# A change to a kernel

A Trainium2 kernel in raw Bass. Each change is traced through the code before it is run; then its result is given, and at the end why.

## The inputs

From the reference program:

~~~python
D_MODEL = 1024
BATCH = 1
SEQ = 1024
DEPTH = 2
SSM_HEADS = 16
SSM_HEAD_DIM = 64
SSM_INNER = SSM_HEADS * SSM_HEAD_DIM
SSM_GROUPS = 2
SSM_STATE = 128
SSM_CONV = 5
SSM_CHUNK = 128
SSM_XBC = SSM_INNER + 2 * SSM_GROUPS * SSM_STATE
POOL_WIDTH = D_MODEL
POOL_WINDOWS = (2, 4, 8, 16)
POOL_GROUP = POOL_WIDTH // len(POOL_WINDOWS)
EVEN_IN = SSM_INNER + SSM_XBC + 2 * SSM_HEADS + POOL_WIDTH
EVEN_MIX = SSM_INNER + POOL_WIDTH
ATT_HEADS = 8
ATT_HEAD_DIM = 64
ATT_BLOCK = 128
REL_BUCKETS = 32
REL_MAX_DIST = 128
FF = 2816
FF_CONV = 3
EPS = 1e-6
N_EVEN = (DEPTH + 1) // 2
N_ODD = DEPTH // 2
kernel_name = 'hybrid_ssd_pool_diffattn_encoder'
~~~

The reference program's inputs, by name, type and shape:

~~~text
x: float32 [1, 1024, 1024]
c: float32 [1, 1024]
norm_g: float32 [2, 4, 1024]
w_ada: float32 [2, 1024, 6144]
b_ada: float32 [2, 6144]
e_w_in: float32 [1, 1024, 3616]
e_conv_w: float32 [1, 5, 1536]
e_conv_b: float32 [1, 1536]
e_dt_bias: float32 [1, 2, 16]
e_a_log: float32 [1, 2, 16]
e_d_skip: float32 [1, 16]
e_ssm_norm: float32 [1, 1024]
e_pool_w: float32 [1, 4, 256, 256]
e_pool_scale: float32 [1, 1024]
e_w_out: float32 [1, 2048, 1024]
o_w_qkv: float32 [1, 1024, 3072]
o_lam_q1: float32 [1, 64]
o_lam_k1: float32 [1, 64]
o_lam_q2: float32 [1, 64]
o_lam_k2: float32 [1, 64]
o_subln: float32 [1, 128]
o_w_o: float32 [1, 1024, 1024]
rel_table: float32 [32, 8]
f_w_up: float32 [2, 1024, 5632]
f_conv_w: float32 [2, 3, 2816]
f_conv_b: float32 [2, 2816]
f_w_down: float32 [2, 2816, 1024]
~~~

## The kernel

This version passes the check below. Parts that the changes do not touch are left out, as marked.

~~~python
from contextlib import ExitStack, contextmanager
import numpy as np
import concourse.bass as bass
from concourse import mybir
P = 128
SEQ = 1024
D = 1024
KT = D // P
CH = SEQ // P
HALF = 512
SSM_HEADS, SSM_HEAD_DIM, SSM_GROUPS, SSM_STATE = 16, 64, 2, 128
HPG = SSM_HEADS // SSM_GROUPS
# ... lines 13 to 27 left out
P_BADA, P_C, P_SSMN, P_PSC, P_SUBLN = 0, 96, 104, 112, 120
# ... lines 29 to 39 left out
    def __init__(self, sem, unit=1):
        self.sem, self.unit, self.n, self.i, self.per = sem, unit, 0, None, 0
    def at(self, back=0):
        v = (self.n - back) * self.unit
        return v if self.i is None else v + self.i * (self.per * self.unit)
# ... lines 45 to 58 left out
def build(nc, io, out, stop="end", dbg=None):
    ctx = ExitStack()
    with ctx:
        base = (nc.sbuf_base + 31) // 32 * 32
        KB = 1024
        def at(name, kb, shape, dt=F32):
            return nc.alloc_sbuf_tensor_at(name, shape, dt, offset=base + int(kb * KB))
        def sem(name):
            return ctx.enter_context(nc.semaphore(name))
# ... lines 68 to 73 left out
        AR = 120
# ... lines 75 to 110 left out
        pG = ctx.enter_context(nc.psum_tensor("psum_gemm", [P, 2, 1024], F32))
        pM = ctx.enter_context(nc.psum_tensor("psum_misc", [P, 2, 1024], F32))
# ... lines 113 to 142 left out
        s_small = sem("dve_small_done")
# ... lines 144 to 159 left out
        def split_hi(act, u0, i=0):
# ... lines 161 to 164 left out
            act.activation(w_hi[:, s], w_raw[:, s], ACT.Copy).then_inc(s_hi, 1)
        def split_lo(dve, u0, i=0):
            s = u0 % 2
            dve.wait_ge(s_hi, u0 + 1 + 2 * i)
            dve.tensor_tensor(w_lo[:, s], w_raw[:, s], w_hi[:, s].bitcast(F32), ALU.subtract).then_inc(s_lo, 1)
        def gemm_tile(pe, u0, ps, nk=KT, cw=P, m=0, rh=None, rl=None, k_wait=None, ks=None):
            s = u0 % 2
            for k in ks or range(nk):
# ... lines 173 to 176 left out
                for n in range(2):
                    o, c = ps[:, n * HALF:(n + 1) * HALF], slice(n * HALF, (n + 1) * HALF)
                    pe.matmul(o, wh, rh[:, k, c], start=(k == 0), stop=False)
                    pe.matmul(o, wh, rl[:, k, c], start=False, stop=False)
                for n in range(2):
                    o, c = ps[:, n * HALF:(n + 1) * HALF], slice(n * HALF, (n + 1) * HALF)
# ... lines 183 to 203 left out
        def o_square_dve(dve, e, k):
# ... lines 205 to 207 left out
            dve.tensor_tensor(sq_sum[:], sq_sum[:], sq[:, k % 2], ALU.add).then_inc(s_addV, 1)
# ... lines 209 to 212 left out
        def add_squares(eng, e, dst, src, added):
            eng.wait_ge(s_sq, KT * e + max(dst, src) + 1)
            eng.tensor_tensor(O[:, dst], O[:, dst], O[:, src], ALU.add).then_inc(added, 1)
        def sums_pe(pe, tile, first=True, last=True):
            for c in range(CH):
                mm = pe.matmul(pM[:, 1, c:c + 1], tile[:, c * P:(c + 1) * P], ones[:, 0:1],
                               start=(first and c == 0), stop=last, skip_group_check=True)
# ... lines 220 to 223 left out
        def rows_pe(pe, e):
            pe.wait_ge(s_rs, e + 1)
            for c in range(CH):
                last = pe.matmul(pM[:, rows_slot(e), c * P:(c + 1) * P], rs[:, c:c + 1].to_broadcast([P, P]), ident[:],
                                 start=True, stop=True)
            last.then_inc(s_R, 1)
        def std_act(act, e):
            act.wait_ge(s_squ, e + 1)
            act.activation(std[:, 0:8], pM[:, 1, 0:8], ACT.Sqrt, bias=eps[:, 0:1], scale=1.0 / D).then_inc(s_std, 1)
# ... lines 233 to 245 left out
        def residual(who, eng, e, g):
# ... lines 247 to 262 left out
            elif who == "dve":
                rstd_dve(eng, e)
                for k in scale_dve(eng, e, O, g):
                    if k not in RES_POOL:
                        eng.wait_ge(s_t1, KT * e + k + 1)
                        eng.tensor_tensor(X[:, k], X[:, k], O[:, k], ALU.add).then_inc(s_resV, 1)
# ... lines 269 to 275 left out
            else:
                for k in RES_POOL:
                    eng.wait_ge(s_t1, KT * e + k + 1)
                    eng.tensor_tensor(X[:, k], X[:, k], O[:, k], ALU.add).then_inc(s_resP, 1)
                    if k == 0 and not last:
                        add_squares(eng, e + 1, 0, 1, s_addP)
        def norm(who, eng, e, src, a, b, between=None):
            between = between or (lambda eng: None)
            n = splits[e]
            def lo(k, done):
# ... lines 286 to 288 left out
                if b and who == "dve":
                    i = eng.scalar_tensor_tensor(Hl[:, k], O[:, k], b(k), Hh[:, k].bitcast(F32), ALU.add, ALU.subtract)
                else:
                    i = eng.tensor_tensor(Hl[:, k], O[:, k], Hh[:, k].bitcast(F32), ALU.subtract)
# ... lines 293 to 296 left out
            elif who == "act":
                std_act(eng, e)
                between(eng)
                for k in range(KT):
# ... lines 301 to 306 left out
                    else:
                        eng.activation(Hh[:, k], O[:, k], ACT.Copy).then_inc(s_nh, 1)
# ... lines 309 to 352 left out
        def ada_dve(dve, b):
            w = ada_src(dve, b)
            n = 7 * (ada_owner(b)[1] - 1)
            for k in range(KT):
# ... lines 357 to 363 left out
                elif k < KT - 1:
                    dve.scalar_tensor_tensor(w[:, 0], w[:, k], c, w[:, 0], ALU.mult, ALU.add).then_inc(s_avc, 1)
                else:
                    dve.scalar_tensor_tensor(ada_r[b % 2][:], w[:, k], c, w[:, 0], ALU.mult, ALU.add).then_inc(s_adaV, 1)
        def ada_pool(pool, b, i=0, per=0):
            w = ada_src(pool, b, i, per)
            n = 3 * (ada_owner(b)[1] - 1) + 3 * per * i
            c = cs_c[:].rearrange("p (k o) -> p k o", o=1).to_broadcast([P, KT, 256])
            pool.tensor_tensor(w, w, c, ALU.mult).then_inc(s_apc, 1)
            pool.wait_ge(s_apc, n + 1)
            pool.tensor_tensor(w[:, 0:4], w[:, 0:4], w[:, 4:8], ALU.add).then_inc(s_apc, 1)
            pool.wait_ge(s_apc, n + 2)
            pool.tensor_tensor(w[:, 0:2], w[:, 0:2], w[:, 2:4], ALU.add).then_inc(s_apc, 1)
# ... lines 377 to 379 left out
            pool.tensor_tensor(ada_r[b % 2][:], w[:, 0], w[:, 1], ALU.add).then_inc(s_adaP, 1)
# ... lines 381 to 415 left out
        def sp_program(sp):
# ... lines 417 to 433 left out
            for n in range(2):
                sp.dma_start(xin[:, :, n * HALF:(n + 1) * HALF],
                             io["x"][0].rearrange("(c p) d -> p c d", p=P)[:, :, n * HALF:(n + 1) * HALF]
# ... lines 437 to 451 left out
            sp.dma_start(edge[:], io["pool_edge"].rearrange("(o g) e -> o g e", o=1).to_broadcast([P, 4, 16])
# ... lines 453 to 511 left out
        def setup_pool(pool):
# ... lines 513 to 525 left out
            pool.wait_ge(s_small, 1)
        PR = (121, 124, 122, 66)
        def setup_pe(pe):
# ... lines 529 to 546 left out
            for n in range(4):
                pe.matmul(pG[0:8, n // 2, (n % 2) * HALF:(n % 2) * HALF + HALF], relt[:], onehot[:, n * HALF:(n + 1) * HALF],
# ... lines 549 to 557 left out
        def setup_dve(dve):
# ... lines 559 to 573 left out
            dve.scalar_tensor_tensor(nlam[:, 0:1], nlam[:, 2:3], -LAM_INIT, nlam[:, 1:2], ALU.add, ALU.subtract
# ... lines 575 to 578 left out
            for n in range(4):
                dve.wait_ge(s_f, n + 2)
                dve.tensor_copy(frow[:, n * HALF:(n + 1) * HALF], pG[0:8, n // 2, (n % 2) * HALF:(n % 2) * HALF + HALF]
# ... lines 582 to 588 left out
        def first_mods_dve(dve):
# ... lines 590 to 598 left out
            dve.tensor_tensor(mods[:, 0:16], pM[:, 1, 512:528], par[:, 0, 0:16], ALU.add).then_inc(s_mods, 1)
            dve.wait_ge(s_mods, 1)
            scale_coef(dve, 0, 0)
            dve.wait_ge(s_small, 1)
        def scale_coef(dve, layer, half):
            m = mods[:, layer * 48 + half * 24 + 8:layer * 48 + half * 24 + 16]
            g = par[:, 1, P_NG + layer * 32 + half * 16:P_NG + layer * 32 + half * 16 + 8]
            dve.scalar_tensor_tensor(coef[:, layer * 4 + half * 2], m, 1.0, g, ALU.add, ALU.mult).then_inc(s_small, 1)
        def gate_coef(dve, layer, half):
            m = mods[:, layer * 48 + half * 24 + 16:layer * 48 + half * 24 + 24]
            g = par[:, 1, P_NG + layer * 32 + half * 16 + 8:P_NG + layer * 32 + half * 16 + 16]
            dve.tensor_tensor(coef[:, layer * 4 + half * 2 + 1], m, g, ALU.mult).then_inc(s_small, 1)
# ... lines 611 to 613 left out
        def inproj_pe(pe):
# ... lines 615 to 618 left out
            def pool_product(n):
                pe.wait_ge(s_pg, 2 * (n + 1))
                g = 3 - n
                for m in range(2):
                    for n in range(2):
# ... lines 624 to 626 left out
                        for k in range(2):
                            last = pe.matmul(pM[:, (q % 3) // 2, (q % 3) % 2 * HALF:(q % 3) % 2 * HALF + HALF],
                                             pool_w[:, 2 * g + k, m * P:(m + 1) * P],
                                             pg[:, k, n * HALF:(n + 1) * HALF], start=(k == 0), stop=(k == 1))
# ... lines 631 to 662 left out
        def inproj_act(act):
            act.wait_ge(s_used, 1)
            act.activation(dt_row[96:128, :], pG[96:128, 0, :], ACT.Copy).then_inc(s_evin[0], 1)
            split_hi(act, 2)
            def yp_evac(q):
# ... lines 668 to 671 left out
                act.activation(ca[:, m, n * HALF:(n + 1) * HALF],
                               pM[:, (q % 3) // 2, (q % 3) % 2 * HALF:(q % 3) % 2 * HALF + HALF], ACT.Copy,
                               scale=par[:, 0, P_PSC + 2 * g + m:P_PSC + 2 * g + m + 1]).then_inc(s_ype, 1)
            act.wait_ge(s_init, 4)
            for j in range(8):
# ... lines 677 to 680 left out
                act.activation(up[:, j % 2, 8:8 + SEQ], pG[:, u % 2], ACT.Copy).then_inc(s_evin[u % 2], 1)
# ... lines 682 to 687 left out
            with act.Fori(0, 6) as i:
                for s in range(2):
                    u = U_XS + s
                    act.wait_ge(s_used, u + 1 + 2 * i)
                    act.activation(cp[:, s, 2:2 + SEQ], pG[:, u % 2], ACT.Copy).then_inc(s_evin[u % 2], 1)
# ... lines 693 to 704 left out
        def inproj_dve(dve):
# ... lines 706 to 715 left out
            for j in range(8):
# ... lines 717 to 729 left out
                dve.scalar_tensor_tensor(pg[:, s], w[:, s, 8:8 + SEQ], 1.0 / POOL_WINDOWS[g],
                                         up[:, s, 8:8 + SEQ], ALU.mult, ALU.subtract).then_inc(s_pg, 1)
# ... lines 732 to 735 left out
            with loop(dve, 6, ((ch, 8),)) as i:
                for s in range(2):
                    u = U_XS + s
                    dve.wait_ge(s_evin[u % 2], u // 2 + 1 + i)
                    for k in range(5):
                        w = par[:, 1, ds(P_CW + k * 12 + s + 2 * i, 1)]
                        o, x_ = ca[:, s], cp[:, s, k:k + SEQ]
                        if k == 0:
                            dve.tensor_scalar(o, x_, w, par[:, 2, ds(P_CB + s + 2 * i, 1)], ALU.mult, ALU.add
                                              ).then_inc(s_cch, 1)
                        else:
                            dve.wait_ge(s_cch, ch.next())
                            dve.scalar_tensor_tensor(o, x_, w, o, ALU.mult, ALU.add
# ... lines 749 to 755 left out
            dve.tensor_tensor(mods[:, 16:96], pM[:, 1, 528:608], par[:, 0, 16:96], ALU.add).then_inc(s_mods, 1)
# ... lines 757 to 762 left out
        def inproj_pool(pool):
# ... lines 764 to 770 left out
            for j in range(8):
# ... lines 772 to 775 left out
                for lv, (src, dst, off, lo, hi) in enumerate(((up, ta, None, 1, 1040), (ta, tb, 1, 2, 1039),
# ... lines 777 to 781 left out
                    pool.tensor_tensor(dst[:, s, lo:hi], src[:, s, l:l + n], src[:, s, r:r + n], ALU.add
# ... lines 783 to 809 left out
        def split_O_act(act, n):
            for k in range(KT):
                if k in (0, LOAD_A):
                    act.wait_ge(s_ypl[k > 0], 16 * (n + 1))
                act.activation(Hh[:, k], O[:, k], ACT.Copy).then_inc(s_oh, 1)
        def split_O_dve(dve, n):
            for k in range(KT):
                dve.wait_ge(s_oh, KT * n + k + 1)
                dve.tensor_tensor(Hl[:, k], O[:, k], Hh[:, k].bitcast(F32), ALU.subtract).then_inc(s_ol, 1)
# ... lines 819 to 832 left out
        def outb_act(act):
            split_O_act(act, 0)
            act.wait_ge(s_ol, KT)
            for j in range(8):
# ... lines 837 to 839 left out
                act.activation(O[:, j % 2], pG[:, j % 2], ACT.Copy).then_inc(s_evb, 1)
# ... lines 841 to 844 left out
                split_lo(dve, U_OUTB + j + 2)
        def outb_pool(pool):
            load_tiles(pool, O, yp_dram)
            for j in range(8):
                pool.wait_ge(s_evb, j + 1)
                pool.dma_start(acc_dram[j], O[:, j % 2]).then_inc(s_accs[j % 2], 16)
            for s in range(2):
                pool.wait_ge(s_accs[s], 64)
        xS = at("x_S", 32, [P, CH, 1024])
        yS = at("y_S", 64, [P, CH, 1024])
        BS = at("B_S", AR + 48, [P, CH, 256])
        Gm = at("G_scores", AR + 56, [P, 2, SEQ])
        tri = at("tri", AR + 64, [P, 2, P])
        mask = at("mask", AR + 65, [P, 2, P])
        maskR = at("mask_r", AR + 66, [P, 2, P], F32R)
        identR = at("ident_r", AR + 67, [P, P], F32R)
        T2 = at("cs_rows", AR + 68, [64, SEQ], F32R)
        csb = at("exp_bias", AR + 72, [P, CH, 32])
        dtT = at("dt_T", AR + 73, [32, SEQ])
        sel = at("sel", AR + 77, [64, 32])
        selR = at("sel_r", AR + 77.25, [64, 32], F32R)
        dskip = at("d_skip", AR + 77.5, [P, 16])
        dtb = at("dt_bias", AR + 77.625, [P, 32])
        alog = at("a_log", AR + 77.75, [P, 32])
        dtS = at("dt_S", AR + 78, [P, CH, 32])
        offE = at("off_decay", AR + 79, [P, CH, 32])
        wS = at("state_weight", AR + 80, [P, CH, 32])
        dec = at("chunk_decay", AR + 81, [P, CH, 32])
        sp_ = at("softplus", AR, [P, 8, 256])
        aS = at("a_S", AR + 8, [P, CH, 32])
        csS = at("cs_S", AR + 9, [P, CH, 32])
        totS = at("tot_S", AR + 10, [P, CH, 32])
        arg = at("exp_args", AR + 11, [P, 2, CH, 32])
        w0 = at("w0", AR + 13, [P, CH, 32])
        E_ = at("decays", AR, [P, 2, 2, SEQ])
        W_ = at("chunk_weights", AR + 16, [P, 2, SEQ])
        xw = at("x_w", AR, [P, 2, 1024])
        tmp = at("off_tmp", AR + 8, [P, 2, 1024])
# ... lines 883 to 889 stand in the diff
                                           sem("cs_rows_lo"))
        s_dif, s_exp, s_M, s_xd, s_y, s_yev = ([sem("diff0"), sem("diff1")], sem("exp_done"), sem("weights_done"),
                                               sem("forward_dt"), sem("y_done"), sem("y_evacuated"))
        s_sum = sem("directions_added")
        s_xw, s_Sp, s_st, s_off, s_tmp, s_yacc = ([sem("xw0"), sem("xw1")], [sem("S0"), sem("S1")],
                                                  [sem("st0"), sem("st1")], [sem("off0"), sem("off1")],
                                                  [sem("offtmp0"), sem("offtmp1")], sem("y_accumulated"))
        s_std2 = [sem("st_decayed0"), sem("st_decayed1")]
        s_yt, s_yz = sem("y_transposed"), sem("y_gated")
        s_acl = sem("acc_loaded")
        s_eva = sem("outa_evacuated")
        NC_CONST = 14
        def ssd1_pool(pool):
            pool.dma_start(dtT[:], dt_dram).then_inc(s_sdl, 16)
            pool.dma_start(dskip[:], io["e_d_skip"].to_broadcast([P, 16])).then_inc(s_sdl, 16)
            pool.dma_start(dtb[:], io["e_dt_bias"].rearrange("a b c -> a (b c)").to_broadcast([P, 32])).then_inc(s_sdl, 16)
            pool.dma_start(alog[:], io["e_a_log"].rearrange("a b c -> a (b c)").to_broadcast([P, 32])).then_inc(s_sdl, 16)
            pool.memset(tri[:], 1.0).then_inc(s_sc, 1)
            pool.memset(mask[:], 0.0).then_inc(s_sc, 1)
            pool.memset(sel[:], 0.0).then_inc(s_sc, 1)
            pool.wait_ge(s_sc, 3)
            for d in range(2):
                pool.affine_select(out=tri[:, d], in_=tri[:, d], compare_op=ALU.is_ge, fill=0.0, base=-d,
                                   pattern=[[1, P]], channel_multiplier=-1).then_inc(s_sc, 1)
            for d, sg in ((0, 1), (1, -1)):
                pool.affine_select(out=mask[:, d], in_=mask[:, d], compare_op=ALU.is_ge, fill=MASKED, base=0,
                                   pattern=[[sg, P]], channel_multiplier=-sg).then_inc(s_sc, 1)
            n = 7
            for half in range(2):
                for d in range(2):
                    pool.wait_ge(s_sc, n)
                    pool.affine_select(out=sel[:, 16 * d:16 * d + 16], in_=sel[:, 16 * d:16 * d + 16],
                                       compare_op=ALU.not_equal, fill=1.0 - 2.0 * d, base=-16 * d - 32 * half,
                                       pattern=[[-1, 16]], channel_multiplier=1).then_inc(s_sc, 1)
                    n += 1
            pool.wait_ge(s_sc, n)
            pool.tensor_copy(maskR[:], mask[:]).then_inc(s_sc, 1)
            pool.tensor_copy(identR[:], ident[:]).then_inc(s_sc, 1)
            pool.tensor_copy(selR[:], sel[:]).then_inc(s_sc, 1)
            assert n + 3 == NC_CONST
            pool.wait_ge(s_sdl, 64)
        def ssd1_pe(pe):
            for c in range(CH):
                s = c % 2
                if c >= 2:
                    pe.wait_ge(s_xsc[s], c // 2)
                for j in range(KT):
                    last = pe.transpose(pG[:, s, j * P:(j + 1) * P], xbc[:, j, c * P:(c + 1) * P], ident[:])
                last.then_inc(s_xst[s], 1)
            for c in range(CH):
                for g in range(2):
                    o = (c % 4) * 256 + g * P
                    last = pe.transpose(pM[:, c // 4, o:o + P], xbc[:, 8 + g, c * P:(c + 1) * P], ident[:])
            last.then_inc(s_bt, 1)
            pe.wait_ge(s_bc, 2)
            for g in range(2):
                for c in range(CH):
                    cc = slice(c * P, (c + 1) * P)
                    last = pe.matmul(pM[:, g, cc], xbc[:, 8 + g, cc], xbc[:, 10 + g, cc], start=True, stop=True)
                last.then_inc(s_bt, 1)
            pe.wait_ge(s_xsc[0], 4)
            pe.wait_ge(s_sdl, 64)
            for c in range(CH):
                last = pe.transpose(pG[:, 0, c * 32:(c + 1) * 32], dtT[:, c * P:(c + 1) * P], ident[0:32, 0:32])
            last.then_inc(s_bt, 1)
        def ssd1_act(act):
            for c in range(0, CH, 2):
                act.wait_ge(s_xst[0], c // 2 + 1)
# ... lines 958 to 964 stand in the diff
                dve.tensor_copy(xS[:, c], pG[:, 1]).then_inc(s_xsc[1], 1)
            dve.wait_ge(s_bt, 1)
            for h in range(2):
                dve.tensor_copy(BS[:, 4 * h:4 * h + 4].rearrange("p c n -> p (c n)"), pM[:, h]).then_inc(s_bc, 1)
        def ssd2_dve(dve):
            n = [0]
            def then(ins):
                ins.then_inc(s_sp, 1)
                n[0] += 1
                dve.wait_ge(s_sp, n[0])
            v, ax, e, d, z, z2, p, r = (sp_[:, k] for k in range(8))
            v3 = v.rearrange("p (c h) -> p c h", c=CH)
            then(dve.tensor_tensor(v3, pG[:, 0, 0:256].rearrange("p (c h) -> p c h", c=CH),
                                   dtb[:].rearrange("p (o h) -> p o h", o=1).to_broadcast([P, CH, 32]), ALU.add))
            then(dve.scalar_tensor_tensor(ax, v, -1.0, v, ALU.mult, ALU.max))
            dve.wait_ge(s_spe, 1)
            then(dve.tensor_scalar(d, e, 2.0, None, ALU.add))
            then(dve.reciprocal(z2, d))
            then(dve.tensor_tensor(z, e, z2, ALU.mult))
            then(dve.tensor_tensor(z2, z, z, ALU.mult))
            then(dve.tensor_scalar(p, z2, 1.0 / 15, None, ALU.mult))
            for k in (13, 11, 9, 7, 5, 3):
                then(dve.scalar_tensor_tensor(p, p, 1.0 / k, z2, ALU.add, ALU.mult))
            then(dve.scalar_tensor_tensor(p, p, 1.0, z, ALU.add, ALU.mult))
            then(dve.tensor_scalar(r, v, 0.0, None, ALU.max))
            then(dve.scalar_tensor_tensor(dtS[:].rearrange("p c h -> p (c h)"), p, 2.0, r, ALU.mult, ALU.add))
            dve.wait_ge(s_spe, 2)
            na = alog[:].rearrange("p (o h) -> p o h", o=1).to_broadcast([P, CH, 32])
            then(dve.scalar_tensor_tensor(aS[:], dtS[:], -1.0, na, ALU.mult, ALU.mult))
            assert n[0] == 17, n
            dve.wait_ge(s_cs2, 1)
            f, b = slice(0, 16), slice(16, 32)
            cf = pM[:, 0, 0:128].rearrange("p (c h) -> p c h", c=CH)
            cb = pM[:, 0, 128:256].rearrange("p (c h) -> p c h", c=CH)
            dve.tensor_copy(csS[:, :, f], cf).then_inc(s_csc, 1)
            dve.tensor_copy(csS[:, :, b], cb).then_inc(s_csc, 1)
            dve.tensor_copy(totS[:].rearrange("p c h -> p (c h)"), pM[:, 0, 512:768]).then_inc(s_csc, 1)
            dve.wait_ge(s_csc, 3)
            dve.tensor_copy(arg[:, 0, :, f], csS[:, :, f]).then_inc(s_csc, 1)
            dve.tensor_tensor(arg[:, 0, :, b], totS[:, :, b], csS[:, :, b], ALU.subtract).then_inc(s_csc, 1)
            dve.tensor_tensor(arg[:, 1, :, f], totS[:, :, f], csS[:, :, f], ALU.subtract).then_inc(s_csc, 1)
# ... lines 1006 to 1011 left out
            dve.tensor_tensor(T2[32:64, :], pG[0:32, 1], T2[0:32, :].bitcast(F32), ALU.subtract).then_inc(s_T2l, 1)
        def ssd2_act(act):
            act.wait_ge(s_sp, 2)
            act.activation(sp_[:, 2], sp_[:, 1], ACT.Exp, scale=-1.0).then_inc(s_spe, 1)
# ... lines 1016 to 1021 left out
            act.activation(T2[0:32, :], pG[0:32, 1], ACT.Copy).then_inc(s_T2h, 1)
# ... lines 1023 to 1031 left out
        def diag_pe(pe):
            def y_of(h):
# ... lines 1034 to 1036 left out
                ps = pM[:, (h % 4) // 2, (h % 2) * HALF:(h % 2) * HALF + HALF]
# ... lines 1038 to 1041 left out
            for h in range(SSM_HEADS):
                for d in range(2):
# ... lines 1044 to 1046 left out
                    for n in range(2):
                        pe.matmul(pG[:, d, n * HALF:(n + 1) * HALF], selR[:, hd:hd + 1].to_broadcast([64, P]),
                                  T2[:, n * HALF:(n + 1) * HALF], start=True, stop=False)
                    for n in range(2):
                        o = pG[:, d, n * HALF:(n + 1) * HALF]
                        last = pe.matmul(o, identR[:], maskR[:, d:d + 1].to_broadcast([P, 4, P]), start=False, stop=True)
# ... lines 1053 to 1069 left out
        def dt_of(d, h):
            return dtS[:, :, 16 * d + h:16 * d + h + 1].to_broadcast([P, CH, P])
# ... lines 1072 to 1076 left out
        def diag_dve(dve):
            def evac(h):
                dve.wait_ge(s_y, h + 1)
                ps = pM[:, (h % 4) // 2, (h % 2) * HALF:(h % 2) * HALF + HALF].rearrange("p (c q) -> p c q", c=CH)
                dve.scalar_tensor_tensor(yS[:, :, h * 64:(h + 1) * 64], xS[:, :, h * 64:(h + 1) * 64],
                                         dskip[:, h:h + 1], ps, ALU.mult, ALU.add).then_inc(s_yev, 1)
            for h in range(SSM_HEADS):
# ... lines 1084 to 1090 left out
                dve.tensor_tensor(E_[:, h % 2, 1], E_[:, h % 2, 1], E_[:, h % 2, 0], ALU.add).then_inc(s_sum, 1)
# ... lines 1092 to 1094 left out
                dve.tensor_tensor(W_[:, h % 2], E_[:, h % 2, 1], Gm[:, h // HPG], ALU.mult).then_inc(s_M, 1)
            for h in range(SSM_HEADS - 3, SSM_HEADS):
                evac(h)
        def heads_of(t, c, d):
            return t[:, c, 16 * d:16 * d + 16].rearrange("p (h o) -> p h o", o=1).to_broadcast([P, 16, 64])
        def as_heads(ap):
            return ap.rearrange("p (h q) -> p h q", h=16)
        def off_pe(pe):
            for t in range(CH):
                for d in range(2):
                    c = t if d == 0 else CH - 1 - t
                    if t >= 1:
# ... lines 1107 to 1109 left out
                        for g in range(2):
                            last = pe.matmul(pM[:, d, g * HALF:(g + 1) * HALF], xbc[:, 10 + g, c * P:(c + 1) * P],
                                             st[:, d, g * HALF:(g + 1) * HALF], start=True, stop=True)
                        last.then_inc(s_off[d], 1)
                    if t < CH - 1:
                        pe.wait_ge(s_xw[d], t + 1)
                        for g in range(2):
                            last = pe.matmul(pG[:, d, g * HALF:(g + 1) * HALF], BS[:, c, g * P:(g + 1) * P],
                                             xw[:, d, g * HALF:(g + 1) * HALF], start=True, stop=True)
                        last.then_inc(s_Sp[d], 1)
        def off_pool(pool):
            n = [0]
            def acc(t, d):
# ... lines 1123 to 1126 left out
                pool.tensor_tensor(yS[:, c], yS[:, c], tmp[:, d], ALU.add).then_inc(s_yacc, 1)
# ... lines 1128 to 1139 left out
        def off_dve(dve):
            for t in range(CH):
                for d in range(2):
# ... lines 1143 to 1149 left out
                    if 1 <= t < CH - 1:
# ... lines 1151 to 1155 left out
                        dve.tensor_tensor(st[:, d], st[:, d], pG[:, d], ALU.add).then_inc(s_st[d], 1)
# ... lines 1157 to 1190 left out
        def outa_dve(dve):
            dve.wait_ge(s_acl, 16)
            for j in range(8):
                dve.wait_ge(s_used, U_OUTA + j + 1)
                dve.tensor_tensor(O[:, j], pG[:, j % 2], acc_in[:, j], ALU.add).then_inc(s_eva, 1)
# ... lines 1196 to 1235 left out
        def ffn_act(act, L, u0):
            def up(t, slot, uu, i):
                n = 22 * L + t
                act.wait_ge(s_used, uu + 1 + 12 * i)
                act.activation(gp[:, 1:1 + SEQ], pG[:, 0], ACT.Copy).then_inc(s_gev, 1)
# ... lines 1241 to 1245 left out
                act.activation(act_h[:, slot], gc[:], ACT.Copy).then_inc(s_ah, 1)
            def nxt(u, i):
                if u < U_END:
# ... lines 1249 to 1251 left out
                    act.activation(w_hi[:, s], w_raw[:, s], ACT.Copy).then_inc(s_hi, 1)
# ... lines 1253 to 1266 left out
        def ffn_dve(dve, L, u0):
            def nxt(u, i):
                if u < U_END:
                    s = u % 2
                    dve.wait_ge(s_hi, u + 1 + 12 * i)
                    dve.tensor_tensor(w_lo[:, s], w_raw[:, s], w_hi[:, s].bitcast(F32), ALU.subtract).then_inc(s_lo, 1)
            def up(t, slot, uu, i):
# ... lines 1274 to 1277 left out
                dve.tensor_scalar(gc[:], gp[:, 0:SEQ], cw[:, ds(P_FCW + t + 4 * i, 1)],
                                  par[:, 2, ds(P_FCB + n + 4 * i, 1)], ALU.mult, ALU.add).then_inc(s_fch, 1)
                dve.wait_ge(s_fch, 2 * n + 1 + 8 * i)
                dve.scalar_tensor_tensor(gc[:], gp[:, 1:1 + SEQ], cw[:, ds(P_FCW + 22 + t + 4 * i, 1)], gc[:],
                                         ALU.mult, ALU.add).then_inc(s_fch, 1)
                dve.wait_ge(s_fch, 2 * n + 2 + 8 * i)
                dve.scalar_tensor_tensor(gc[:], gp[:, 2:2 + SEQ], cw[:, ds(P_FCW + 44 + t + 4 * i, 1)], gc[:],
                                         ALU.mult, ALU.add).then_inc(s_fconv, 1)
# ... lines 1286 to 1288 left out
                dve.tensor_tensor(gc[:], gc[:], pG[:, 1], ALU.mult).then_inc(s_vev, 1)
                nxt(uu + 3, i)
                dve.wait_ge(s_ah, n + 1 + 4 * i)
                dve.tensor_tensor(act_l[:, slot], gc[:], act_h[:, slot].bitcast(F32), ALU.subtract).then_inc(s_al, 1)
            def down(j, uu, i, cw, base_t, base_dn, squares=False):
                nm = cw // P
                for m in range(nm):
                    t = j * nm + m
                    if m == nm - 1:
                        dve.wait_ge(s_used, uu + 1 + 12 * i)
                    else:
                        dve.wait_ge(s_dn, 26 * L + base_dn + j * (nm - 1) + m + 1 + 4 * i)
                    dve.wait_ge(s_dev[t % 2], 24 * L + (base_t + t) // 2 + 1 + 4 * i)
                    dve.tensor_tensor(O[:, t], O[:, t], pM[:, t % 2], ALU.add).then_inc(s_dev[t % 2], 1)
                    if squares and t >= 2:
                        o_square_dve(dve, 4 + 4 * L, t - 1)
                nxt(uu + 2, i)
            for k in range(KT):
                dve.memset(O[:, k], 0.0).then_inc(s_init, 1)
            dve.memset(gp[:, 0:1], 0.0).then_inc(s_init, 1)
            dve.memset(gp[:, SEQ + 1:SEQ + 2], 0.0).then_inc(s_init, 1)
            dve.wait_ge(s_init, 8 + 10 * (L + 1))
            with dve.Fori(0, 5) as i:
                for t in range(4):
                    up(t, t, u0 + 2 * t, i)
                for j in range(4):
                    down(j, u0 + 8 + j, i, 256, 0, 0)
            for t in range(2):
                up(20 + t, t, u0 + 60 + 2 * t, 0)
            for j in range(2):
                down(j, u0 + 64 + j, 0, 512, 40, 20, True)
            o_square_dve(dve, 4 + 4 * L, KT - 1)
        q_s = at("q_split", AR, [P, 2, SEQ], F32R)
        k_h = at("k_hi", AR + 8, [P, 2, SEQ], F32R)
        k_l = at("k_lo", AR + 16, [P, 2, SEQ], F32R)
        v_t = at("v_T", AR + 24, [P, SEQ])
        v_h = at("v_hi", AR + 28, [P, CH, P], F32R)
        v_l = at("v_lo", AR + 32, [P, CH, P], F32R)
# ... lines 1327 to 1334 stand in the diff
                                              sem("v_hi_done"), sem("v_lo_done"))
        s_qk, s_add, s_nm, s_pe, s_r, s_a1, s_a2 = (sem("scores_done"), sem("bias_added"), sem("max_negated"),
                                                    sem("probs_done"), sem("sums_inverted"), sem("att1"), sem("att2"))
# ... lines 1338 to 1344 stand in the diff
            pe.wait_ge(s_lo, U_ATT + 1)
            gemm_tile(pe, U_ATT, pM[:, 0], rh=Hh, rl=Hl, k_wait=normed(pe, 5)).then_inc(s_used, 1)
        def att_pe(pe, hh, i, last_head=False):
            V = att_vals(hh, i)
            u0 = U_ATT + 3 * hh
            def o_norm(k):
                if k == 3:
                    pe.wait_ge(s_osq, V(1, 1))
                    o_sums_pe(pe, pG[:, 1])
                if k == 7:
                    pe.wait_ge(s_ors, V(1, 1))
                    o_rows_pe(pe, pG[:, 0])
            def scores(b):
                for m in range(2):
                    if b >= 1:
                        pe.wait_ge(s_add, V(16, 2 * b - 1 + m))
                    for n in range(2):
                        for part, kk in ((0, k_h), (1, k_l)):
                            last = pe.matmul(pM[:, m, n * HALF:(n + 1) * HALF], q_s[:, m, b * P:(b + 1) * P],
                                             kk[:, m, n * HALF:(n + 1) * HALF], start=(part == 0), stop=(part == 1))
                    last.then_inc(s_qk, 1)
            def first_scores(k):
                if k == 4:
                    pe.wait_ge(s_ql, V(6, 6))
                    scores(0)
                if k == 7:
                    scores(1)
            def next_k(ks):
                if not last_head:
                    part = gemm_tile(pe, u0 + 3, pM[:, 0], rh=Hh, rl=Hl, ks=ks)
                    if KT - 1 in ks:
                        part.then_inc(s_used, 1)
            for j, ps, hook in ((1, pM[:, 1], o_norm), (2, pG[:, 1], first_scores)):
                pe.wait_ge(s_lo, u0 + j + 1 + 6 * i)
                gemm_tile(pe, u0 + j, ps, rh=Hh, rl=Hl, k_wait=hook).then_inc(s_used, 1)
            pe.wait_ge(s_of, V(1, 1))
            pe.wait_ge(s_vt, V(1, 1))
            for c in range(CH):
                last = pe.transpose(pG[:, 0, c * P:(c + 1) * P], v_t[:, c * P:(c + 1) * P], ident[:])
            last.then_inc(s_vT, 1)
            for b in range(CH):
                if b + 2 < CH:
                    scores(b + 2)
                elif b == CH - 2:
                    pe.wait_ge(s_add, V(16, 15))
                    pe.wait_ge(s_lo, u0 + 4 + 6 * i)
                    next_k(range(0, 3))
                else:
                    next_k(range(3, 4))
                pe.wait_ge(s_a2, V(8, b + 1))
                if b >= 1:
                    pe.wait_ge(s_aTl, V(8, b))
                for c in range(CH):
                    last = pe.transpose(pG[:, 1, c * P:(c + 1) * P], a_[:, c * P:(c + 1) * P], ident[:])
                last.then_inc(s_aT, 1)
                if b == 1:
                    pe.wait_ge(s_vl, V(1, 1))
                if b >= 1:
                    av(pe, b - 1, V)
            next_k(range(4, KT))
            av(pe, CH - 1, V)
        def o_sums_pe(pe, ps):
            for c in range(CH):
                last = pe.matmul(ps[:, c:c + 1], S_[:, 0, 0, c * P:(c + 1) * P], ones[:, 0:1], start=True, stop=True)
            last.then_inc(s_ost, 1)
        def o_rows_pe(pe, ps):
            for c in range(CH):
                last = pe.matmul(ps[:, c * P:(c + 1) * P], sm[:, 1, c:c + 1].to_broadcast([P, P]), ident[:],
                                 start=True, stop=True)
# ... lines 1414 to 1432 stand in the diff
            u0 = U_ATT + 3 * hh
            def nxt(u):
                s = u % 2
                act.wait_ge(s_loaded[s], 16 * (u // 2 + 1) + 48 * i)
                act.wait_ge(s_used, u - 1 + 6 * i)
                act.activation(w_hi[:, s], w_raw[:, s], ACT.Copy).then_inc(s_hi, 1)
            lo, hi = slice(0, 64), slice(64, 128)
            act.wait_ge(s_used, u0 + 1 + 6 * i)
            nxt(u0 + 2)
            for src, dst, m in ((lo, lo, 0), (lo, hi, 0), (hi, hi, 1), (hi, lo, 1)):
                act.activation(k_h[dst, m], pM[src, 0], ACT.Copy).then_inc(s_qh, 1)
            act.wait_ge(s_ost, V(1, 1))
            o_std_act(act, pG[:, 1])
            act.wait_ge(s_used, u0 + 2 + 6 * i)
            act.activation(q_s[lo, 0], pM[lo, 1], ACT.Copy, scale=ATT_DH ** -0.5).then_inc(s_qh, 1)
            act.activation(q_s[hi, 1], pM[hi, 1], ACT.Copy, scale=ATT_DH ** -0.5).then_inc(s_qh, 1)
            nxt(u0 + 3)
            def probs(b):
                act.wait_ge(s_nm, V(8, b + 1))
                for m in range(2):
                    act.activation(S_[:, b % 2, m], S_[:, b % 2, m], ACT.Exp, bias=sm[:, 0, 2 + m:3 + m],
                                   accum_out=sm[:, 0, 4 + m:5 + m]).then_inc(s_pe, 1)
            def split_att(b):
# ... lines 1456 to 1467 stand in the diff
                    probs(b + 1)
                if b == 0:
                    act.wait_ge(s_vT, V(1, 1))
                    act.activation(v_h[:].rearrange("p c e -> p (c e)"), pG[:, 0], ACT.Copy).then_inc(s_vh, 1)
# ... lines 1472 to 1480 stand in the diff
        def att_dve(dve, hh, i):
            V = att_vals(hh, i)
            u0 = U_ATT + 3 * hh
            def nxt(u):
                s = u % 2
                dve.wait_ge(s_hi, u + 1 + 6 * i)
                dve.tensor_tensor(w_lo[:, s], w_raw[:, s], w_hi[:, s].bitcast(F32), ALU.subtract).then_inc(s_lo, 1)
            lo, hi = slice(0, 64), slice(64, 128)
            nxt(u0 + 2)
            for n, (src, dst, m) in enumerate(((lo, lo, 0), (lo, hi, 0), (hi, hi, 1), (hi, lo, 1))):
                dve.wait_ge(s_qh, V(6, (2, 2, 4, 4)[n]))
                dve.tensor_tensor(k_l[dst, m], pM[src, 0], k_h[src, m].bitcast(F32), ALU.subtract).then_inc(s_ql, 1)
            dve.wait_ge(s_ostd, V(1, 1))
            dve.reciprocal(sm[:, 1, 0:8], sm[:, 1, 8:16]).then_inc(s_ors, 1)
            for n, (src, dst, m) in enumerate(((lo, hi, 0), (hi, lo, 1))):
                dve.wait_ge(s_qh, V(6, n + 5))
                dve.scalar_tensor_tensor(q_s[dst, m], pM[src, 1], ATT_DH ** -0.5, q_s[src, m].bitcast(F32),
                                         ALU.mult, ALU.subtract).then_inc(s_ql, 1)
            nxt(u0 + 3)
            def add_bias(b):
                for m in range(2):
                    dve.wait_ge(s_qk, V(16, 2 * b + m + 1))
                    if b == 0 and m == 0:
# ... lines 1504 to 1509 stand in the diff
                                             scalar=-3.0e38, op0=ALU.add, op1=ALU.max, accum_out=sm[:, 0, m:m + 1]
                                             ).then_inc(s_add, 1)
                dve.wait_ge(s_add, V(16, 2 * b + 2))
# ... lines 1513 to 1526 stand in the diff
                if b + 1 < CH:
                    add_bias(b + 1)
                if b == 1:
# ... lines 1530 to 1544 stand in the diff
                pool.wait_ge(s_fs, 32)
            pool.dma_start(strip[:], skew_dram[ds(hh + 2 * i, 1)].rearrange("a p c -> (a p) c")).then_inc(s_strip, 16)
            pool.wait_ge(s_of, V(1, 1))
# ... lines 1548 to 1556 stand in the diff
            o_sums_pe(pe, pM[:, 0])
            pe.wait_ge(s_ors, ATT_HEADS + 1)
            o_rows_pe(pe, pM[:, 1])
            gemm8_pe(pe, U_WO, s_evo, lambda k: pe.wait_ge(s_ol, KT + k + 1))
        def wo_act(act):
            act.wait_ge(s_ost, ATT_HEADS + 1)
            o_std_act(act, pM[:, 0])
            act.wait_ge(s_of, ATT_HEADS + 1)
            split_O_act(act, 2)
            def ready(j):
                act.wait_ge(s_used, U_WO + j + 1)
                split_hi(act, U_WO + j + 2)
                act.wait_ge(s_evo, j + 1)
            o_squares_act(act, 6, ready)
        def wo_dve(dve):
            dve.wait_ge(s_ostd, ATT_HEADS + 1)
            dve.reciprocal(sm[:, 1, 0:8], sm[:, 1, 8:16]).then_inc(s_ors, 1)
            dve.wait_ge(s_oR, ATT_HEADS + 1)
            o_norm_dve(dve, O[:, ATT_HEADS - 1], pM[:, 1])
            split_O_dve(dve, 1)
            dve.wait_ge(s_ol, 2 * KT)
            for j in range(8):
                dve.wait_ge(s_used, U_WO + j + 1)
                dve.tensor_copy(O[:, j], pG[:, j % 2]).then_inc(s_evo, 1)
                split_lo(dve, U_WO + j + 2)
                if j:
                    o_square_dve(dve, 6, j)
        def wo_pool(pool):
            load_tiles(pool, O, o_dram[1:ATT_HEADS], ATT_HEADS - 1)
        ost = at("out_stage", AR, [P, CH, D])
        s_xo, s_xoc, s_out = sem("out_transposed"), sem("out_copied"), sem("out_saved")
        def out_pe(pe):
            for c in range(CH):
                if c >= 2:
                    pe.wait_ge(s_xoc, c - 1)
                for j in range(KT):
                    last = pe.transpose(pG[:, c % 2, j * P:(j + 1) * P], X[:, j, c * P:(c + 1) * P], ident[:])
                last.then_inc(s_xo, 1)
        def out_act(act):
            for c in range(CH):
                act.wait_ge(s_xo, c + 1)
                act.activation(ost[:, c], pG[:, c % 2], ACT.Copy).then_inc(s_xoc, 1)
# ... lines 1599 to 1603 left out
        dumps = {"setup": X, "norm": Hh, "inproj": xbc, "mix0": O, "gate": O, "res0": X, "ffn0": X, "att": v_t, "wo": O}
# ... lines 1605 to 1719 left out
~~~

## The check

Each version is built for the chip and then run in the instruction-level simulator with its race detector on. The run must end, and the outputs must be finite and agree with the reference within bounds. A version can fail by a data race, a semaphore race, a deadlock, NaN or inf, wrong values, a read of memory that it has not written, or a refusal by the build. The simulator fills memory that was never written with NaN and refuses most reads of bytes that still belong to an earlier tile.

## Change 1, to the kernel above

~~~diff
--- before.py
+++ after.py
@@ -883,7 +883,7 @@
         st = at("state", AR + 16, [P, 2, 1024])
         s_sdl, s_sc = sem("ssd_loaded"), sem("ssd_consts")
         s_xst, s_xsc = [sem("xs_T0"), sem("xs_T1")], [sem("xs_copied0"), sem("xs_copied1")]
-        s_bt, s_bc, s_gc = sem("B_transposed"), sem("B_copied"), sem("G_copied")
+        s_bt, s_bc = sem("B_transposed"), sem("B_copied")
         s_sp, s_spe, s_cs2, s_csc = (sem("softplus_steps"), sem("softplus_exp"),
                                                   sem("cumsum_done"), sem("cumsum_copied"))
         s_ex, s_T2h, s_T2l = (sem("decays_exp"), sem("cs_rows_hi"),
@@ -958,7 +958,7 @@
                 act.activation(xS[:, c], pG[:, 0], ACT.Copy).then_inc(s_xsc[0], 1)
             for g in range(2):
                 act.wait_ge(s_bt, g + 2)
-                act.activation(Gm[:, g], pM[:, g], ACT.Copy).then_inc(s_gc, 1)
+                act.activation(Gm[:, g], pM[:, g], ACT.Copy)
         def ssd1_dve(dve):
             for c in range(1, CH, 2):
                 dve.wait_ge(s_xst[1], c // 2 + 1)
@@ -1327,8 +1327,7 @@
         strip = at("bias_strip", AR + 36, [P, STRIP])
         S_ = at("scores", AR + 44, [P, 2, 2, SEQ])
         a_ = at("att", AR + 60, [P, SEQ])
-        aT_h = at("att_T_hi", AR + 64, [P, 2, CH, P], F32R)
-        aT_l = at("att_T_lo", AR + 72, [P, 2, CH, P], F32R)
+        aT = at("att_T", AR + 64, [P, 2, CH, 2, P], F32R)
         sm = at("att_small", MS + 5.25, [P, 2, 16])
         gate = at("wait_holder", MS + 5.375, [P, 16])
         s_qh, s_ql, s_vt, s_vT, s_vh, s_vl = (sem("qk_hi"), sem("qk_lo"), sem("v_copied"), sem("v_transposed"),
@@ -1338,7 +1337,8 @@
         s_aT, s_aTh, s_aTl, s_av = sem("att_transposed"), sem("att_T_hi_done"), sem("att_T_lo_done"), sem("av_done")
         s_on, s_osq, s_ost, s_ors, s_oR, s_of, s_os = (sem("o_copied"), sem("o_squared"), sem("o_sums"), sem("o_rstd"),
                                                        sem("o_rstd_rows"), sem("o_normed"), sem("o_saved"))
-        s_ostd, s_vz = sem("o_std"), sem("v_T_zeroed")
+        s_sc, s_oc = sem("second_map_scaled"), sem("o_part_copied")
+        s_ostd = sem("o_std")
         def att_vals(hh, i):
             return lambda per, k: per * hh + k + i * (2 * per)
         def att_first_k_pe(pe):
@@ -1414,19 +1414,23 @@
             last.then_inc(s_oR, 1)
         def av(pe, b, V):
             pe.wait_ge(s_aTl, V(8, b + 1))
-            s = b % 2
+            if b >= 4:
+                pe.wait_ge(s_on, V(8, b - 3))
+            s, o = b % 2, pG[:, 0, (b % 4) * 2 * P:(b % 4 + 1) * 2 * P]
             for c in range(CH):
-                o = pG[:, 0, b * P:(b + 1) * P]
-                pe.matmul(o, v_h[:, c], aT_h[:, s, c], start=(c == 0), stop=False)
-                pe.matmul(o, v_h[:, c], aT_l[:, s, c], start=False, stop=False)
-                last = pe.matmul(o, v_l[:, c], aT_h[:, s, c], start=False, stop=(c == CH - 1))
+                if c:
+                    pe.matmul(o[:, 0:P], v_l[:, c - 1], aT[:, s, c - 1, 0], start=False, stop=False,
+                              skip_group_check=True)
+                if c == CH - 1:
+                    pe.matmul(o[:, 0:P], v_l[:, c], aT[:, s, c, 0], start=False, stop=False, skip_group_check=True)
+                last = pe.matmul(o, v_h[:, c], aT[:, s, c], start=(c == 0), stop=(c == CH - 1), skip_group_check=True)
             last.then_inc(s_av, 1)
         def o_std_act(act, ps):
             act.activation(sm[:, 1, 8:16], ps[:, 0:8], ACT.Sqrt, bias=eps[:, 0:1], scale=1.0 / P).then_inc(s_ostd, 1)
         def att_start_dve(dve):
-            dve.memset(v_t[:], 0.0).then_inc(s_vz, 1)
+            dve.memset(v_t[:], 0.0).then_inc(s_small, 1)
         def att_start_act(act):
-            act.wait_ge(s_vz, 1)
+            act.wait_ge(s_small, 9)
             act.activation(S_[:, 0, 0], v_t[:], ACT.Square).then_inc(s_osq, 1)
         def att_act(act, hh, i):
             V = att_vals(hh, i)
@@ -1456,12 +1460,18 @@
                 act.wait_ge(s_aT, V(8, b + 1))
                 if b >= 2:
                     act.wait_ge(s_av, V(8, b - 1))
-                act.activation(aT_h[:, b % 2].rearrange("p c q -> p (c q)"), pG[:, 1], ACT.Copy).then_inc(s_aTh, 1)
+                act.activation(aT[:, b % 2, :, 0], pG[:, 1].rearrange("p (c q) -> p c q", c=CH), ACT.Copy).then_inc(s_aTh, 1)
+            def scale_second(b):
+                act.wait_ge(s_r, V(16, 2 * b + 2))
+                if b >= 2:
+                    act.wait_ge(s_a2, V(8, b - 1))
+                act.activation(S_[:, b % 2, 1], S_[:, b % 2, 1], ACT.Copy, scale=sm[:, 0, 8:9]).then_inc(s_sc, 1)
             probs(0)
             act.wait_ge(s_used, u0 + 3 + 6 * i)
             act.wait_ge(s_os, V(16, 16))
             act.activation(v_t[:], pG[:, 1], ACT.Copy).then_inc(s_vt, 1)
             for b in range(CH):
+                scale_second(b)
                 if b >= 1:
                     split_att(b - 1)
                 if b + 1 < CH:
@@ -1472,9 +1482,7 @@
                 if b == 1:
                     nxt(u0 + 4)
             split_att(CH - 1)
-            act.wait_ge(s_av, V(8, 8))
-            act.activation(v_t[:], pG[:, 0], ACT.Copy).then_inc(s_on, 1)
-            act.wait_ge(s_on, V(1, 1))
+            act.wait_ge(s_on, V(8, 8))
             act.activation(S_[:, 0, 0], v_t[:], ACT.Square).then_inc(s_osq, 1)
         def o_norm_dve(dve, dst, ps):
             dve.scalar_tensor_tensor(dst, v_t[:], nlam[:, 4:5], ps, ALU.mult, ALU.mult).then_inc(s_of, 1)
@@ -1504,6 +1512,8 @@
                         dve.wait_ge(s_strip, V(16, 16))
                     if b >= 1:
                         dve.wait_ge(s_nm, V(8, b))
+                    if b >= 2 and m == 0:
+                        dve.wait_ge(s_a2, V(8, b - 1))
                     dve.memset(gate[:, 2 * b + m:2 * b + m + 1], 0.0)
                     dve.tensor_tensor_reduce(out=S_[:, b % 2, m], in0=pM[:, m],
                                              in1=strip[:, (CH - 1 - b) * P:(CH - 1 - b) * P + SEQ], scale=1.0,
@@ -1513,14 +1523,23 @@
                 dve.tensor_scalar(sm[:, 0, 2:4], sm[:, 0, 0:2], -1.0, None, ALU.mult).then_inc(s_nm, 1)
             def split_att(b):
                 dve.wait_ge(s_aTh, V(8, b + 1))
-                dve.tensor_tensor(aT_l[:, b % 2].rearrange("p c q -> p (c q)"), pG[:, 1],
-                                  aT_h[:, b % 2].rearrange("p c q -> p (c q)").bitcast(F32), ALU.subtract
-                                  ).then_inc(s_aTl, 1)
+                dve.tensor_tensor(aT[:, b % 2, :, 1], pG[:, 1].rearrange("p (c q) -> p c q", c=CH),
+                                  aT[:, b % 2, :, 0].bitcast(F32), ALU.subtract).then_inc(s_aTl, 1)
+            def o_block(b):
+                dve.wait_ge(s_av, V(8, b + 1))
+                o = pG[:, 0, (b % 4) * 2 * P:(b % 4 + 1) * 2 * P]
+                dve.tensor_copy(v_t[:, b * P:(b + 1) * P], o[:, 0:P]).then_inc(s_oc, 1)
+                dve.wait_ge(s_oc, V(8, b + 1))
+                dve.tensor_tensor(v_t[:, b * P:(b + 1) * P], v_t[:, b * P:(b + 1) * P], o[:, P:2 * P], ALU.add
+                                  ).then_inc(s_on, 1)
             dve.wait_ge(s_oR, V(1, 1))
             o_norm_dve(dve, v_t[:], pG[:, 0])
             add_bias(0)
             for b in range(CH):
                 dve.wait_ge(s_pe, V(16, 2 * b + 2))
+                if b >= 1:
+                    dve.wait_ge(s_a1, V(8, b))
+                    dve.wait_ge(s_sc, V(8, b))
                 dve.reciprocal(sm[:, 0, 6:8], sm[:, 0, 4:6]).then_inc(s_r, 1)
                 dve.wait_ge(s_r, V(16, 2 * b + 1))
                 dve.tensor_tensor(sm[:, 0, 8:9], sm[:, 0, 7:8], nlam[:, 0:1], ALU.mult).then_inc(s_r, 1)
@@ -1530,15 +1549,15 @@
                     dve.wait_ge(s_vh, V(1, 1))
                     dve.tensor_tensor(v_l[:].rearrange("p c e -> p (c e)"), pG[:, 0],
                                       v_h[:].rearrange("p c e -> p (c e)").bitcast(F32), ALU.subtract).then_inc(s_vl, 1)
-                dve.wait_ge(s_r, V(16, 2 * b + 2))
-                dve.wait_ge(s_a1, V(8, b + 1))
-                dve.scalar_tensor_tensor(a_[:], S_[:, b % 2, 1], sm[:, 0, 8:9], a_[:], ALU.mult, ALU.add
-                                         ).then_inc(s_a2, 1)
                 if b >= 1:
                     split_att(b - 1)
+                if b >= 2:
+                    o_block(b - 2)
                 if b == 2:
                     nxt(u0 + 4)
             split_att(CH - 1)
+            o_block(CH - 2)
+            o_block(CH - 1)
         def att_pool(pool, hh, i):
             V = att_vals(hh, i)
             if hh == 0:
@@ -1548,9 +1567,13 @@
             pool.dma_start(o_dram[ds(hh + 2 * i, 1)].rearrange("a p s -> (a p) s"), v_t[:]).then_inc(s_os, 16)
             for b in range(CH):
                 pool.wait_ge(s_r, V(16, 2 * b + 1))
+                s0 = S_[:, b % 2, 0]
+                pool.tensor_tensor(s0, s0, sm[:, 0, 6:7].to_broadcast([P, SEQ]), ALU.mult).then_inc(s_a1, 1)
+                pool.wait_ge(s_a1, V(8, b + 1))
+                pool.wait_ge(s_sc, V(8, b + 1))
                 if b >= 1:
                     pool.wait_ge(s_aT, V(8, b))
-                pool.tensor_tensor(a_[:], S_[:, b % 2, 0], sm[:, 0, 6:7].to_broadcast([P, SEQ]), ALU.mult).then_inc(s_a1, 1)
+                pool.tensor_tensor(a_[:], s0, S_[:, b % 2, 1], ALU.add).then_inc(s_a2, 1)
         s_evo = sem("wo_evacuated")
         def wo_pe(pe):
             pe.wait_ge(s_osq, ATT_HEADS + 1)
~~~

### Trace

1. The diff, in its order.
- `s_gc` is dropped, and the `Gm` copy from `pM[:, g]` loses its increment.
- `aT_h` and `aT_l` (8 KiB each) become one `aT` of [P, 2, 8, 2, 128], 16 KiB at AR + 64.
- `s_vz` is dropped. `s_sc, s_oc` are created in the attention section, and `att_start` uses `s_small`.
- `av` writes 256-column outputs in `pG[:, 0]`, with slot `b % 4`.
- ACT gets a strided hi split and `scale_second`, and its final copy to `v_t` goes.
- DVE gets `o_block` and waits on `s_a2`, `s_a1` and `s_sc`, and loses its combine into `a_`.
- Pool scales `S_[.., 0]` in place and adds `S_[.., 1]` into `a_`.

2. `s_gc`. Could a reader of `Gm` lose its wait? With the name gone and no left-out line altered, a wait on it would be a NameError. The printed readers in `diag_dve` have hidden waits, none of which can have been on `s_gc`. Removing an increment nobody waits on removes no edge.

3. `aT` space: 2·8·2·128·4 = 16384 bytes, AR + 64 to AR + 80, the same span as the old pair. Hi is written by ACT at `aT[:, s, :, 0]` and lo by DVE at `[:, s, :, 1]`, both before `s_aTl` reaches b + 1, which `av` waits for. Both halves are therefore written before the matmul. The moving operand is 2·128 = 256 columns per chunk, legal for one bank.

4. `s_small`: the 8 coefficient increments (2 layers, 2 halves, scale and gate) would make the memset the 9th. The call sites of most are left out, so this is not decided here.

5. The name `s_sc`. It already exists in `build`: `s_sdl, s_sc = sem("ssd_loaded"), sem("ssd_consts")`. The attention section rebinds the same local variable. Which semaphore does `ssd1_pool` use? It is a nested function, so it looks the name up when called. `att_pe` calls `o_sums_pe` and `av`, which are defined below it, so bodies are called after definitions. The calls of the ssd functions are in left-out lines, but engine programs assembled after all the parts would all see "second_map_scaled".

6. In that case `ssd1_pool` adds 3 memsets, 2 tri, 2 mask, 4 sel and 3 copies = 14 (`NC_CONST`) to the semaphore the attention uses. At hh = 0, i = 0, Pool's `pool.wait_ge(s_sc, V(8, b + 1))` needs 1 at b = 0 and 8 at b = 7; both are met at 14. At head 1, b = 6 it needs 15, while 8 scalings have brought it to 22. No printed line clears it, and V grows only linearly, so every such wait is 14 counts loose.

7. Does another wait order Pool's read of `S_[:, b % 2, 1]` after ACT's scaling? At b = 0, Pool waits `s_r` ≥ 1 and its own `s_a1` ≥ 1, then reads. ACT waits `s_r` ≥ 2 and writes `S_[:, 0, 1]` in place, incrementing only `s_sc`. Nothing else links the two: ACT write and Pool read of the same 4 KiB per partition are unordered. DVE's `wait_ge(s_sc, V(8, b))`, which protects `sm[:, 0, 8:9]` from being overwritten while ACT reads it, is loose likewise.

8. `av` banks, independent of the name. `o = pG[:, 0, (b % 4) * 256 : ...]`: b = 0 and 1 use columns 0 to 511, bank 0 of that slot; b = 2 and 3 use 512 to 1023, the next bank. `start` at c = 0 of block 1 clears bits over bank 0, but block 0 is finished in PE order, so its data stay. The `v_l` products for c − 1 come after the start, so that chain adds up.

9. Can PE write a bank while DVE reads it? DVE at b = 2 runs `split_att(1)`, which raises `s_aTl` to 2, then `o_block(0)`: `wait_ge(s_av, 1)`, and reads columns 0 to 255. PE in its iteration b = 2 reaches `av(1)`, which waits only `s_aTl` ≥ 2 (its `s_on` guard is for b ≥ 4) and writes columns 256 to 511. Both are released by the same event, in the same bank and all quadrants. The Trainium skill's PSUM page says a TensorE write and a VectorE read of one bank and quadrant collide even at disjoint columns.

10. A middle trip: `av(5)` waits `s_on` ≥ 2, so blocks 0 and 1 are read out by then, but not block 4, which is in bank 0 too; and `av(4)` waits only `s_on` ≥ 1 while `o_block(1)` may be reading bank 0. `av(3)` and `o_block(2)` meet in the second bank just as `av(1)` and `o_block(0)` do. The old code read `pG[:, 0]` only after `s_av` reached 8, so this overlap is new.

11. Deadlock check. PE's `av(4)` in iteration 5 needs `o_block(0)` from DVE iteration 2, which needs `av(0)` from PE iteration 1. `add_bias(b + 1)` needs `s_a2` = b, Pool's trip b − 1, whose inputs come from earlier DVE and ACT trips. At the end ACT waits `s_on` = 8, produced by `o_block(7)` after `av(7)`, which needs only ACT's earlier split. No cycle appears.

12. `a_` reuse: Pool waits `s_aT` ≥ b before overwriting, so transposes have read it. `v_t`: PE's transposes of V precede `s_vT`, hence `v_h`, `av` and `o_block`; ordered. Pool touches only SBUF, so PSUM legality holds.

13. Weighing. The bank overlap of step 9 follows wholly from printed lines; the rebound `s_sc` of steps 5 to 7 gives an unordered ACT write and Pool read in the first head, provided programs are called late. The increments themselves are widely separated phases, so the symptom forecast is a data race rather than a semaphore race. Values might also go wrong, but the detector should meet the unordered accesses first.

Verdict before the run: it fails with a data race (chance of passing: 4 in 100).

### Result

The version failed with a data race.

~~~text
RaceCondition: Single-core race (core 0)
WRITE(scores_133) without proper synchronization with prior op READ(scores_133) which is Pool instruction #219, but this WRITE is only synchronized with Pool instructions through #215.
Prior Instruction I-12452 :  PL TensorTensor wait:S[second_map_scaled]>=R[Pool_tmp_12448] out=[dt.float32@att_134_set:[[1024, 128], [1, 1024]]] in=[dt.float32@scores_133_set:[[4096, 128], [1, 1024]], dt.float32@scores_133_set+1024:[[4096, 128], [1, 1024]]] op=AluOpType.add  update:S[att2]++1
Current Instruction I-8580 : ACT Activation wait:S[sums_inverted]>=R[Activation_tmp_8577] out=[dt.float32@scores_133_set+1024:[[4096, 128], [1, 1024]]] in=[dt.float32@scores_133_set+1024:[[4096, 128], [1, 1024]], 0, dt.float32@att_small_136_set+8:[[32, 128], [1, 1]], 0] func=ActivationFunctionType.Copy  update:S[second_map_scaled]++1
~~~

## Trying a fix

Steps 5 to 7 found it: Pool's I-12452 passed `second_map_scaled` early and read `scores_133` before ACT's I-8580, synchronized only through #215, wrote offset 1024, `S_[:, 0, 1]`. A separate local name restores both semaphores. Alternating banks also mend the overlap of steps 9 and 10.

~~~diff
--- before.py
+++ after.py
@@ -1338,5 +1338,5 @@
         s_on, s_osq, s_ost, s_ors, s_oR, s_of, s_os = (sem("o_copied"), sem("o_squared"), sem("o_sums"), sem("o_rstd"),
                                                        sem("o_rstd_rows"), sem("o_normed"), sem("o_saved"))
-        s_sc, s_oc = sem("second_map_scaled"), sem("o_part_copied")
+        s_scaled2, s_oc = sem("second_map_scaled"), sem("o_part_copied")
         s_ostd = sem("o_std")
         def att_vals(hh, i):
@@ -1415,7 +1415,7 @@
         def av(pe, b, V):
             pe.wait_ge(s_aTl, V(8, b + 1))
-            if b >= 4:
-                pe.wait_ge(s_on, V(8, b - 3))
-            s, o = b % 2, pG[:, 0, (b % 4) * 2 * P:(b % 4 + 1) * 2 * P]
+            if b >= 2:
+                pe.wait_ge(s_on, V(8, b - 1))
+            s, o = b % 2, pG[:, 0, (b % 2) * HALF:(b % 2) * HALF + 2 * P]
             for c in range(CH):
                 if c:
@@ -1466,5 +1466,5 @@
                 if b >= 2:
                     act.wait_ge(s_a2, V(8, b - 1))
-                act.activation(S_[:, b % 2, 1], S_[:, b % 2, 1], ACT.Copy, scale=sm[:, 0, 8:9]).then_inc(s_sc, 1)
+                act.activation(S_[:, b % 2, 1], S_[:, b % 2, 1], ACT.Copy, scale=sm[:, 0, 8:9]).then_inc(s_scaled2, 1)
             probs(0)
             act.wait_ge(s_used, u0 + 3 + 6 * i)
@@ -1528,5 +1528,5 @@
             def o_block(b):
                 dve.wait_ge(s_av, V(8, b + 1))
-                o = pG[:, 0, (b % 4) * 2 * P:(b % 4 + 1) * 2 * P]
+                o = pG[:, 0, (b % 2) * HALF:(b % 2) * HALF + 2 * P]
                 dve.tensor_copy(v_t[:, b * P:(b + 1) * P], o[:, 0:P]).then_inc(s_oc, 1)
                 dve.wait_ge(s_oc, V(8, b + 1))
@@ -1540,5 +1540,5 @@
                 if b >= 1:
                     dve.wait_ge(s_a1, V(8, b))
-                    dve.wait_ge(s_sc, V(8, b))
+                    dve.wait_ge(s_scaled2, V(8, b))
                 dve.reciprocal(sm[:, 0, 6:8], sm[:, 0, 4:6]).then_inc(s_r, 1)
                 dve.wait_ge(s_r, V(16, 2 * b + 1))
@@ -1571,5 +1571,5 @@
                 pool.tensor_tensor(s0, s0, sm[:, 0, 6:7].to_broadcast([P, SEQ]), ALU.mult).then_inc(s_a1, 1)
                 pool.wait_ge(s_a1, V(8, b + 1))
-                pool.wait_ge(s_sc, V(8, b + 1))
+                pool.wait_ge(s_scaled2, V(8, b + 1))
                 if b >= 1:
                     pool.wait_ge(s_aT, V(8, b))
~~~

Pool's add now waits for exactly b + 1 scalings of its own head, and `ssd1_pool` keeps `ssd_consts`. `av(b)` shares a bank only with `o_block(b - 2)`, which its new wait covers. That read stands in DVE trip b, before `split_att(b)` of the next trip or the tail, so no cycle arises. What remains is a hidden fault around the dropped `s_gc` or the shared `s_small`, or a left-out name equal to `s_oc`. Chance of passing: 85 in 100.

The patched version passed the check.

The run confirms the separate name and the new slots together; the bank hunk was not tested alone, and the patched version was not run on a chip. The patch cures the fault, and undoes nothing the change set out to do except four output slots, now two. "Shares a bank only with `o_block(b - 2)`" is too narrow: the V copies read both banks of `pG[:, 0]`, ordered before `av(0)` through `s_vl`, and earlier blocks of the same parity share one.

## Why change 1 failed

The deciding rule is Python's, read from the code: a nested function looks up a name when it is called, so a later binding in `build` also redirects the earlier `ssd1_pool`. Its 14 increments land on the attention's semaphore. The call site is left out, but the run fits this.

Before the change the printed code bound `s_sc` once, and DVE scaled and added the second map itself after `s_r` and `s_a1`, so no other engine's scaling of the second map had to be awaited.

The bank rule is separate: by the Trainium skill's PSUM page, a TensorE write and a VectorE read must not meet in one bank and quadrant. The patched version puts consecutive blocks in different banks.

A chip would be harmed too: by the code, Pool may add an unscaled or half-scaled second map (not run).

The trace in hindsight. The forecast was right. Steps 5 to 7 decided it; they assumed late calls in left-out lines, which the message supports.

- Step 7, on DVE's `wait_ge(s_sc, V(8, b))`: it is loose, but it is not what protects `sm[:, 0, 8:9]`. DVE first waits for `s_pe` from `probs(b)`, which ACT runs after `scale_second(b - 1)`, so that overwrite stays ordered.
- Step 9, "Both are released by the same event": PE also waits `s_a2` ≥ 3 before `av(1)`, and `o_block(0)` waits `s_av` ≥ 1. The same-bank overlap still stands unordered in the failing version.
- Step 10, "`o_block(1)` may be reading bank 0": `av(4)` needs `s_aTl` ≥ 5, from DVE's iteration 5, after `o_block(1)` in iteration 3. Also, "read `pG[:, 0]` only after `s_av` reached 8" omits the V copies.
- Step 11, "needs only ACT's earlier split": `av(7)` needs DVE's `s_aTl` = 8 and `s_on` ≥ 4.

The patched version lacks the bank overlap: blocks alternate banks by `(b % 2) * HALF`, and `av` waits `s_on` ≥ b − 1. Step 4's doubt is settled for the checker by that pass.

To carry over. When a change adds a semaphore variable to a builder made of nested functions, search the whole enclosing function for the same name and add up what earlier sections put on it before trusting its waits.
